# A change to a kernel

A Trainium2 kernel in Tile. Each change is traced through the code before it is run; then its result is given, and at the end why.

## The reference

~~~python
import math
import jax, jax.numpy as jnp
from jax import lax
import numpy as np
D_MODEL = 1024
BATCH = 1
SEQ = 1024
DEPTH = 1
DA_HEADS = 4
DA_HEAD_DIM = 64
DA_Q_BLOCK = 128
SW_HEADS = 8
SW_KV_HEADS = 2
SW_HEAD_DIM = 64
SW_WINDOW = 128
D_FF = 2816
CONV_WIDTH = 3
EPS = 1e-6
NEG_INF = -1e30
N_BRANCHES = 2
DA_QK_WIDTH = DA_HEADS * 2 * DA_HEAD_DIM
DA_V_WIDTH = DA_HEADS * 2 * DA_HEAD_DIM
SW_Q_WIDTH = SW_HEADS * SW_HEAD_DIM
SW_KV_WIDTH = SW_KV_HEADS * SW_HEAD_DIM
IN_SPLITS = (DA_QK_WIDTH, DA_QK_WIDTH, DA_V_WIDTH, SW_Q_WIDTH, SW_KV_WIDTH, SW_KV_WIDTH, D_MODEL, D_MODEL)
IN_COLS = 3 * DA_QK_WIDTH + SW_Q_WIDTH + 2 * SW_KV_WIDTH + N_BRANCHES * D_MODEL
kernel_name = "hybrid_diffattn_swa_sinks_convffn"
def rmsnorm(x, w):
    xf = x.astype(jnp.float32)
    y = xf * lax.rsqrt(jnp.mean(xf * xf, axis=-1, keepdims=True) + EPS)
    return (y * w.astype(jnp.float32)).astype(x.dtype)
def alibi_slopes(n_heads):
    h = jnp.arange(1, n_heads + 1, dtype=jnp.float32)
    return jnp.exp2(-8.0 * h / n_heads)
def split_cols(proj):
    idx = []
    acc = 0
    for w in IN_SPLITS[:-1]:
        acc += w
        idx.append(acc)
    return jnp.split(proj, idx, axis=-1)
def diff_attention(q, k, v, lam, lam_init, subln_w):
    B, S, _ = q.shape
    H, d = DA_HEADS, DA_HEAD_DIM
    nb = S // DA_Q_BLOCK
    q = q.reshape(B, S, H, 2, d)
    k = k.reshape(B, S, H, 2, d)
    v = v.reshape(B, S, H, 2 * d)
    slopes = alibi_slopes(H)
    qb = jnp.moveaxis(q.reshape(B, nb, DA_Q_BLOCK, H, 2, d), 1, 0)
    key_pos = jnp.arange(S)
    scale = d ** -0.5
    def block(args):
        q_blk, i = args
        s = jnp.einsum('bqhcd,bshcd->bhcqs', q_blk, k, preferred_element_type=jnp.float32) * scale
        q_pos = i * DA_Q_BLOCK + jnp.arange(DA_Q_BLOCK)
        dist = q_pos[:, None] - key_pos[None, :]
        logits = s - slopes[:, None, None, None] * dist.astype(jnp.float32)
        logits = jnp.where(dist >= 0, logits, NEG_INF)
        p = jax.nn.softmax(logits, axis=-1)
        a = p[:, :, 0] - lam * p[:, :, 1]
        return jnp.einsum('bhqs,bshe->bqhe', a.astype(v.dtype), v)
    o = lax.map(block, (qb, jnp.arange(nb)))
    o = jnp.moveaxis(o, 0, 1).reshape(B, S, H, 2 * d)
    o = rmsnorm(o, subln_w) * (1.0 - lam_init)
    return o.reshape(B, S, H * 2 * d)
def sliding_window_attention(q, k, v, sinks):
    B, S, _ = q.shape
    W, KVH, d = SW_WINDOW, SW_KV_HEADS, SW_HEAD_DIM
    G = SW_HEADS // KVH
    nb = S // W
    qb = q.reshape(B, nb, W, KVH, G, d)
    def windows(t):
        tb = t.reshape(B, nb, W, KVH, d)
        tpad = jnp.concatenate([jnp.zeros_like(tb[:, :1]), tb], axis=1)
        return jnp.concatenate([tpad[:, :-1], tpad[:, 1:]], axis=2)
    kw, vw = windows(k), windows(v)
    s = jnp.einsum('bnqkgd,bnskd->bnkgqs', qb, kw, preferred_element_type=jnp.float32) * (d ** -0.5)
    q_loc = jnp.arange(W) + W
    k_loc = jnp.arange(2 * W)
    dist = q_loc[:, None] - k_loc[None, :]
    key_abs = jnp.arange(nb)[:, None] * W + k_loc[None, :] - W
    valid = ((dist >= 0) & (dist < W))[None, :, :] & (key_abs >= 0)[:, None, :]
    slopes = alibi_slopes(SW_HEADS).reshape(KVH, G)
    logits = s - slopes[:, :, None, None] * dist.astype(jnp.float32)
    logits = jnp.where(valid[None, :, None, None], logits, NEG_INF)
    sink = jnp.broadcast_to(sinks.astype(jnp.float32).reshape(KVH, G, 1, 1), logits.shape[:-1] + (1,))
    p = jax.nn.softmax(jnp.concatenate([logits, sink], axis=-1), axis=-1)[..., :-1]
    o = jnp.einsum('bnkgqs,bnskd->bnqkgd', p.astype(v.dtype), vw)
    return o.reshape(B, S, KVH * G * d)
def conv_ffn(xn, w_up, conv_w, conv_b, w_down):
    S = xn.shape[1]
    u = xn @ w_up
    upad = jnp.pad(u, ((0, 0), (CONV_WIDTH - 1, 0), (0, 0)))
    c = conv_b
    for j in range(CONV_WIDTH):
        c = c + upad[:, j:j + S] * conv_w[j]
    gate, val = jnp.split(c, 2, axis=-1)
    return (jax.nn.silu(gate) * val) @ w_down
def setup_inputs(seed: int = 0) -> dict:
    key = jax.random.key(seed)
    ks = jax.random.split(key, 18)
    f32 = jnp.float32
    nrm = lambda k, shape, s: jax.random.normal(k, shape, f32) * s
    return {
        "x": nrm(ks[0], (BATCH, SEQ, D_MODEL), 1.0),
        "norm_mix_w": 1.0 + nrm(ks[1], (DEPTH, D_MODEL), 0.02),
        "w_in": nrm(ks[2], (DEPTH, D_MODEL, IN_COLS), D_MODEL ** -0.5),
        "lambda_q1": nrm(ks[3], (DEPTH, DA_HEAD_DIM), 0.1),
        "lambda_k1": nrm(ks[4], (DEPTH, DA_HEAD_DIM), 0.1),
        "lambda_q2": nrm(ks[5], (DEPTH, DA_HEAD_DIM), 0.1),
        "lambda_k2": nrm(ks[6], (DEPTH, DA_HEAD_DIM), 0.1),
        "subln_w": 1.0 + nrm(ks[7], (DEPTH, 2 * DA_HEAD_DIM), 0.02),
        "sinks": nrm(ks[8], (DEPTH, SW_HEADS), 0.5),
        "w_br_da": nrm(ks[9], (DEPTH, DA_V_WIDTH, D_MODEL), DA_V_WIDTH ** -0.5),
        "w_br_sw": nrm(ks[10], (DEPTH, SW_Q_WIDTH, D_MODEL), SW_Q_WIDTH ** -0.5),
        "w_mix_out": nrm(ks[11], (DEPTH, D_MODEL, D_MODEL), D_MODEL ** -0.5),
        "norm_ffn_w": 1.0 + nrm(ks[12], (DEPTH, D_MODEL), 0.02),
        "w_up": nrm(ks[13], (DEPTH, D_MODEL, 2 * D_FF), D_MODEL ** -0.5),
        "conv_w": nrm(ks[14], (DEPTH, CONV_WIDTH, 2 * D_FF), CONV_WIDTH ** -0.5),
        "conv_b": nrm(ks[15], (DEPTH, 2 * D_FF), 0.02),
        "w_down": nrm(ks[16], (DEPTH, D_FF, D_MODEL), D_FF ** -0.5),
        "norm_final_w": 1.0 + nrm(ks[17], (D_MODEL,), 0.02),
    }
def reference(x, norm_mix_w, w_in, lambda_q1, lambda_k1, lambda_q2, lambda_k2, subln_w, sinks,
              w_br_da, w_br_sw, w_mix_out, norm_ffn_w, w_up, conv_w, conv_b, w_down, norm_final_w):
    for l in range(DEPTH):
        lam_init = 0.8 - 0.6 * math.exp(-0.3 * l)
        xn = rmsnorm(x, norm_mix_w[l])
        proj = xn @ w_in[l]
        da_q, da_k, da_v, sw_q, sw_k, sw_v, g_da, g_sw = split_cols(proj)
        lam = (jnp.exp(jnp.sum(lambda_q1[l].astype(jnp.float32) * lambda_k1[l].astype(jnp.float32)))
               - jnp.exp(jnp.sum(lambda_q2[l].astype(jnp.float32) * lambda_k2[l].astype(jnp.float32)))
               + lam_init)
        y_da = diff_attention(da_q, da_k, da_v, lam, lam_init, subln_w[l])
        y_sw = sliding_window_attention(sw_q, sw_k, sw_v, sinks[l])
        merged = jax.nn.sigmoid(g_da) * (y_da @ w_br_da[l]) + jax.nn.sigmoid(g_sw) * (y_sw @ w_br_sw[l])
        x = x + merged @ w_mix_out[l]
        xn = rmsnorm(x, norm_ffn_w[l])
        x = x + conv_ffn(xn, w_up[l], conv_w[l], conv_b[l], w_down[l])
    return rmsnorm(x, norm_final_w)
_drawn_inputs = setup_inputs
def setup_inputs(seed=0):
    import zlib
    import numpy as np
    out = dict(_drawn_inputs(seed))
    spreads = {}
    factors = {'norm_mix_w': 3.219,
     'lambda_q1': 4.548,
     'lambda_k1': 3.298,
     'lambda_q2': 64.0,
     'subln_w': 6.116,
     'sinks': 32.133,
     'norm_ffn_w': 4.194,
     'conv_b': 4.136,
     'norm_final_w': 8.241}
    for name, (base, spread) in spreads.items():
        noise = np.random.default_rng([zlib.crc32(name.encode()), seed]).standard_normal(out[name].shape)
        drawn = base * np.exp(spread * noise) if base else spread * noise
        out[name] = __import__('jax').numpy.asarray(drawn.astype(out[name].dtype))
    for name, factor in factors.items():
        out[name] = (out[name] * factor).astype(out[name].dtype)
    return out
~~~

## The kernel

This version passes the check below. Parts that the changes do not touch are left out, as marked.

~~~python
import math
from contextlib import ExitStack, nullcontext
import numpy as np
import concourse.bass as bass
import concourse.tile as tile
from concourse import mybir
from concourse.masks import make_identity
F32 = mybir.dt.float32
F32R = mybir.dt.float32r
AF = mybir.ActivationFunctionType
ALU = mybir.AluOpType
PSUM = bass.MemoryType.PSUM
DRAM = bass.MemoryType.DRAM
P = 128
D = 1024
T = 1024
KC = D // P
NB = T // P
H2 = 512
DFF = 2816
NF = DFF // P
# ... lines 22 to 31 left out
C_NM, C_NF, C_NO, C_CB, C_CW, C_SUB, C_QS, C_SINK, C_LAM = 0, 8, 16, 24, 68, 200, 201, 205, 213
NVEC = C_LAM + 256
class Trunk:
# ... lines 35 to 42 left out
        self.hs, self.defer, self.late = {}, [], []
# ... lines 44 to 46 left out
    def tl(self, pool, shape, tag, dt=F32, **kw):
        return pool.tile(shape, dt, tag=tag, name=self.name(tag), **kw)
# ... lines 49 to 51 left out
    def ahead(self, n):
        while len(self.wq) < n and self.wsrc and (self.wsrc[0][1] != "pair" or self.uw):
# ... lines 54 to 59 left out
            elif nk == "pair":
                first, skip = eng or (False, 0)
# ... lines 62 to 67 left out
    def sum_pair(self, src, first=False, idle=None):
# ... lines 69 to 74 left out
        tt = nc.gpsimd.tensor_tensor
# ... lines 76 to 80 left out
    def split_pair(self, g, v, sa, sb, skip=0, end=4):
# ... lines 82 to 107 left out
    def mm3_both(self, ps, w, act, kcs=range(KC), late=(), o=0):
# ... lines 109 to 114 left out
    def mm3(self, ps, w, act, half, kcs=range(KC), first=True, last=True, o=0):
# ... lines 116 to 128 left out
    def rstd_cols(self, ssq_ps, n, width):
# ... lines 130 to 132 left out
        rs = self.tl(self.st, [P, 8], "rs")
        self.pow = nc.gpsimd.tensor_tensor(rs[:, :n], ms[:, :n], self.mhalf[:, :n], ALU.pow)
        return rs
    def spread(self, ps, rs, b0, n=4):
        for b in range(n):
            self.nc.tensor.transpose(ps[:, b * P:(b + 1) * P], rs[:, b0 + b:b0 + b + 1].to_broadcast([P, P]), self.ident)
    def run(self):
        nc, tc = self.nc, self.tc
        with ExitStack() as ctx:
# ... lines 142 to 144 left out
            self.cp = ctx.enter_context(tc.tile_pool(name="cp", bufs=1))
            self.st = ctx.enter_context(tc.tile_pool(name="st", bufs=4))
# ... lines 147 to 153 left out
            self.vecs = self.cp.tile([P, NVEC], F32, name="vecs")
# ... lines 155 to 157 left out
            self.rstd = self.cp.tile([P, T], F32, name="rstd")
# ... lines 159 to 165 left out
            self.xp = self.xctx.enter_context(tc.tile_pool(name="xp", bufs=1, side="right", reuse_waits="tile"))
# ... lines 167 to 169 left out
            self.psS = self.pctx.enter_context(tc.tile_pool(name="psS", bufs=2, space=PSUM, reuse_waits="tile"))
            self.psG = self.pctx.enter_context(tc.tile_pool(name="psG", bufs=2, space=PSUM, reuse_waits="tile"))
            self.psT = self.pctx.enter_context(tc.tile_pool(name="psT", bufs=2, space=PSUM, reuse_waits="tile"))
            gctx = ExitStack()
            self.gpool = gctx.enter_context(tc.tile_pool(name="gp", bufs=2, reuse_waits="tile"))
# ... lines 175 to 202 left out
    def project(self):
# ... lines 204 to 207 left out
        with ExitStack() as ctx:
            e = ctx.enter_context
            psA = self.psT = e(tc.tile_pool(name="psA", bufs=8, space=PSUM, reuse_waits="tile"))
            tx = e(tc.tile_pool(name="tx", bufs=1, side="right", reuse_waits="tile"))
            self.uw = e(tc.tile_pool(name="uwa", bufs=2, reuse_waits="tile"))
            self.sfp = e(tc.tile_pool(name="sfa", bufs=2, reuse_waits="tile")), "sf"
# ... lines 214 to 217 left out
            bank = lambda: self.tl(psA, [P, H2], "t")
# ... lines 219 to 237 left out
            with tc.tile_pool(name="xrp", bufs=6, reuse_waits="tile") as xrp:
                def load(kc, cuts=((0, T),)):
                    x = xr[kc] = self.tl(xrp, [P, T], "xr")
                    for a, b in cuts:
                        nc.sync.dma_start(x[:, a:b], self.xT[kc, :, a:b])
                        if not ws:
                            ws.append(self.load_w(*self.wsrc.pop(0)))
                        nc.scalar.mul(self.xh[kc][:, a:b], x[:, a:b], wcol(kc))
                        nc.vector.scalar_tensor_tensor(self.xl[kc][:, a:b], x[:, a:b], wcol(kc), self.xh[kc][:, a:b].bitcast(F32), ALU.mult, ALU.subtract)
                    for n in range(len(ws)):
                        blocks(n, [kc])
                def square(kc):
# ... lines 250 to 252 left out
                    else:
                        sq = self.tl(self.sfp[0], [P, T], "sf")
                        nc.scalar.activation(sq, x, AF.Square)
                        nc.vector.tensor_tensor(acc, acc, sq, ALU.add)
                    nc.scalar.mul(x, x, wcol(kc))
                wcol = lambda kc: self.vecs[:, C_NM + kc:C_NM + kc + 1]
                for i, kc in enumerate(rows[:6]):
                    load(kc, ((0, H2), (H2, T)) if i == 0 else ((0, T),))
                    if i in (1, 3):
                        ws.append(self.load_w(*self.wsrc.pop(0), pool=(self.uw, "sh", "sl") if i == 3 else None))
# ... lines 263 to 270 left out
                ssq = bank()
                self.col_sums(ssq, [acc], NB, 0)
                rs = self.rstd_cols(ssq, 8, D)
                wg = self.next_w()
                pg = [bank()]
                for hf in range(2):
                    self.mm3(pg[0], wg, self.xact, 0, *((range(5), True, False), (range(5, KC), False, True))[hf])
                    self.spread(ssq, rs, hf * 4)
                    nc.vector.tensor_copy(self.rstd[:, hf * H2:(hf + 1) * H2], ssq)
                parts(0)
                for k in range(1, 4):
                    if k == 3:
                        us = [self.tl(xrp, [P, T], "xr") for _ in range(3)]
                        for hf in range(2):
                            for u, hv in zip(us, ps):
                                cols = slice(hf * H2, (hf + 1) * H2)
                                nc.vector.tensor_tensor(u[:, cols], hv[hf], self.rstd[:, cols], ALU.mult)
                    diffs(k)
                    parts(k)
                pg.append(bank())
                self.mm3(pg[1], wg, self.xact, 1)
                for m, u in zip(self.plain, us):
                    self.keep(m, u, (xrp, "xr"))
            self.B = {}
            for k in range(4):
                for n, (t, half, kc) in {"B11": (None, 0, k), "B21": (None, 0, k + 4), "B22": (None, 1, k + 4),
                                         "T1": (0, 0, k), "T3": (0, 1, k), "T4": (1, 0, k), "T2": (1, 1, k)}.items():
                    hl = self.xact(kc, half) if t is None else [x[:, half * H2:(half + 1) * H2] for x in ts[k][t]]
                    self.B[n, k] = tuple(hl)
            tp = e(tc.tile_pool(name="tpa", bufs=1, reuse_waits="tile"))
            for m in self.plain[3:]:
                for hf, p in enumerate(pg):
                    g = self.tl(tp, [P, H2], ("u3", "u4")[hf])
                    nc.scalar.copy(g, p)
                    nc.scalar.dma_start(self.gd[m - 18, :, hf * H2:(hf + 1) * H2], g)
                if m == self.plain[3]:
                    with tc.issue_after(self.pow.ins):
                        wg, pg = self.next_w(), [bank() for _ in range(2)]
                    for hf in range(2):
                        self.mm3(pg[hf], wg, self.xact, hf)
            prods = (("P1", "A11", "B11"), ("P2", "A12", "B21"), ("P5", "S1", "T1"), ("P7", "S3", "T3"), ("P3", "S4", "B22"),
                     ("P6", "S2", "T2"), ("P4", "A22", "T4"))
            for j, ms in enumerate(self.pairs):
                w = self.next_w()
                pp = {}
                for name, a, b in (prods[i] for i in ((0, 1, 4, 2, 3, 5, 6) if j == 0 else (0, 1, 2, 5, 3, 4, 6))):
                    pp[name] = bank()
                    self.product(pp[name], w[a], b)
                us = [self.tl(tp, [P, T], "us", bufs=3) for _ in range(2)]
                self.recombine(pp, us, tp, 0)
                for m, u in zip(ms, us):
                    if self.kind[m] == "g":
                        nc.sync.dma_start(self.gd[m - 18], u)
                    else:
                        nc.gpsimd.tensor_tensor(u, u, self.rstd, ALU.mult)
                        self.keep(m, u, (tp, "hi"))
        self.uw = None
    def recombine(self, ps, us, tp, o):
        nc = self.nc
        c11, c12, c21, c22 = (us[w][:, o + hf * H2:o + (hf + 1) * H2] for w in range(2) for hf in range(2))
        s1, u2, u3, u4 = (self.tl(tp, [P, H2], n, bufs=1) for n in ("s1", "u2", "u3", "u4"))
        tt = nc.vector.tensor_tensor
        nc.scalar.copy(s1, ps["P1"])
        tt(c11, ps["P2"], s1, ALU.add)
        tt(u2, ps["P6"], s1, ALU.add)
        tt(u3, ps["P7"], u2, ALU.add)
        tt(c22, ps["P5"], u3, ALU.add)
# ... lines 338 to 368 stand in the diff
            nc.sync.dma_start(self.qd[m, 0], u)
            return
        hi = self.tl(to[0], [P, T], to[1], F32R)
        if self.kind[m] == "q":
            s = -0.125 * 4.0 ** (m + 1) if m < 4 else self.vecs[:, C_QS + m - 12:C_QS + m - 11]
            nc.scalar.mul(hi, u, s)
            nc.vector.scalar_tensor_tensor(u.bitcast(F32R), u, s, hi.bitcast(F32), ALU.mult, ALU.subtract)
        else:
            nc.scalar.copy(hi, u)
            nc.vector.tensor_tensor(u.bitcast(F32R), u, hi.bitcast(F32), ALU.subtract)
        nc.sync.dma_start(self.qd[m, 0], hi.bitcast(F32))
        nc.sync.dma_start(self.qd[m, 1], u)
    def attention(self):
        nc, tc = self.nc, self.tc
        with ExitStack() as ctx:
            e = ctx.enter_context
            self.ap = e(tc.tile_pool(name="ap", bufs=1, side="right", reuse_waits="tile"))
            self.fpool = e(tc.tile_pool(name="fyp", bufs=1, side="right", reuse_waits="tile"))
# ... lines 387 to 389 left out
            for c in range(2):
                a = C_LAM + 128 * c
                nc.vector.tensor_tensor(lt, self.vecs[:, a:a + 64], self.vecs[:, a + 64:a + 128], ALU.mult)
                nc.vector.tensor_reduce(ls[:, c:c + 1], lt, axis=mybir.AxisListType.X, op=ALU.add)
# ... lines 394 to 398 left out
            nc.vector.tensor_scalar(self.nsink, self.vecs[:, C_SINK:C_SINK + 8], -1.0, None, ALU.mult)
            self.subw = self.cp.tile([P, 1], F32, name="subw")
            nc.vector.tensor_scalar(self.subw, self.vecs[:, C_SUB:C_SUB + 1], 1.0 - LAM_INIT, None, ALU.mult)
            self.bias = ap.tile([P, T + 256], F32, name="bias")
            nc.sync.dma_start(self.bias, self.bias_d)
            later = []
# ... lines 405 to 407 left out
            for u in range(6):
                if st is None:
# ... lines 410 to 412 left out
                elif u == 4:
# ... lines 414 to 416 left out
                for i in range(NB):
# ... lines 418 to 430 left out
                    if later:
                        later.pop(0)()
                st = None
                if u < 4:
                    later = self.da_norm(u, y)
            self.flush(0)
    def store(self, dst, src):
        self.stores.append((dst, src))
    def flush(self, keep):
        while len(self.stores) > keep:
            self.nc.scalar.dma_start(*self.stores.pop(0))
    def back_half(self, m, hf):
        if hf == 0:
            self.pw = self.next_w()
        ps = self.tl(self.psG, [P, H2], "g")
        self.mm3(ps, self.pw, self.xact, hf)
        g = self.tl(self.gpool, [P, H2], "g", bufs=2)
        self.nc.scalar.copy(g, ps)
        self.nc.scalar.dma_start(self.gd[m - 18, :, hf * H2:(hf + 1) * H2], g)
    def q_stacks(self, u):
        r = []
        for m in ((u,), (12, 13), (14, 15))[max(u - 3, 0)]:
            for c in range(2):
                a, b = slice(c * 64, c * 64 + 64), slice(64 - c * 64, 128 - c * 64)
                s = self.tl(self.ap, [P, T], "u", F32R, bufs=11)
                for part, to in enumerate((a, b)):
                    self.nc.sync.dma_start(s[to].bitcast(F32), self.qd[m, part, a])
                r.append(s)
        return r
    def k_stack(self, m, c):
        r = []
        for part in range(2):
            t = self.tl(self.ap, [P, T], "u", F32R, bufs=11)
            for to in range(2):
                self.nc.sync.dma_start(t[64 * to:64 * to + 64].bitcast(F32), self.qd[m, part, c * 64:c * 64 + 64])
            r.append(t)
# ... lines 467 to 490 left out
        for part in range(2):
# ... lines 492 to 529 left out
        ps = self.tl(self.psT, [P, H2], "t")
# ... lines 531 to 537 left out
    def da_norm(self, h, y):
        nc, ap = self.nc, self.ap
        sqs, s0 = [], self.s0
        for hf in range(2):
            sqs.append(self.tl(ap, [P, H2], "sq", bufs=1))
            nc.scalar.activation(sqs[hf], y[:, hf * H2:(hf + 1) * H2], AF.Square)
            if hf == 0:
                ssq = self.tl(self.psT, [P, H2], "t")
                self.col_sums(ssq, sqs, 4, 0)
        box = []
        def sums():
# ... lines 549 to 553 left out
            rs = self.rstd_cols(t, 8, P)
            nc.gpsimd.tensor_tensor(rs, rs, r0, ALU.mult)
            box.append(rs)
        def half(hf):
            ps = self.tl(self.psT, [P, H2], "t")
            self.spread(ps, box[0], hf * 4)
            yy = y[:, hf * H2:(hf + 1) * H2]
            nc.vector.scalar_tensor_tensor(yy, yy, self.subw, ps, ALU.mult, ALU.mult)
            if hf == 1:
                self.store(self.yd[h], y)
# ... lines 564 to 596 left out
        self.last = nc.vector.reciprocal(s[:, 3, :], s[:, 2, :])
# ... lines 598 to 625 left out
    def rest(self, gctx):
        nc, tc = self.nc, self.tc
        with ExitStack() as ctx:
# ... lines 629 to 631 left out
            with gctx, ExitStack() as bctx:
                yrp = bctx.enter_context(tc.tile_pool(name="yrp", bufs=4, reuse_waits="tile"))
                yp = bctx.enter_context(tc.tile_pool(name="yp", bufs=1, reuse_waits="tile"))
                bp = bctx.enter_context(tc.tile_pool(name="bp", bufs=2, reuse_waits="tile"))
                parts = []
                for c in range(8):
# ... lines 638 to 640 left out
                    parts.append(self.split(*(yp.tile([P, T], F32R, name=f"y{p}{c}") for p in "hl"), r))
# ... lines 642 to 645 left out
                mp = mctx.enter_context(tc.tile_pool(name="mp", bufs=1, side="right", reuse_waits="tile"))
                for m in range(KC):
                    w = self.next_w()
                    gs = []
                    for br in range(2):
                        g = self.tl(bp, [P, T], "gr", bufs=4)
                        nc.sync.dma_start(g, self.gd[8 * br + m])
                        i = nc.gpsimd.tensor_tensor(g, g, self.rstd, ALU.mult)
                        if m == 0:
                            tc.add_manual_dep(i.ins, self.last.ins.name, mybir.DependencyInfo(mybir.DependencyClass.Sync, mybir.DependencyReason.DATA),
                                              reason="softmax first")
                        with tc.issue_after(self.hi.ins) if br else nullcontext():
                            nc.scalar.activation(g, g, AF.Sigmoid)
                        gs.append(g)
                    ps = self.tl(self.psS, [P, T], "sc")
                    self.mm3_both(ps, w, yact[0], range(4))
                    nc.vector.tensor_tensor(gs[0], gs[0], ps, ALU.mult)
                    for hf in range(2):
# ... lines 664 to 666 left out
                        nc.vector.tensor_tensor(g, g, ps, ALU.mult)
                    (nc.vector if m == KC - 1 else nc.gpsimd).tensor_tensor(gs[0], gs[0], gs[1], ALU.add)
                    a = mp.tile([P, T], F32R, name=f"mh{m}")
                    b = mp.tile([P, T], F32R, name=f"ml{m}")
                    nc.scalar.copy(a, gs[0])
                    nc.vector.tensor_tensor(b, gs[0], a.bitcast(F32), ALU.subtract)
                    mh.append(a)
                    ml.append(b)
# ... lines 675 to 677 left out
    def split(self, hi, lo, src, eng=None):
        self.nc.scalar.copy(hi, src)
        self.lo = (eng or self.nc.vector).tensor_tensor(lo, src, hi.bitcast(F32), ALU.subtract)
        return hi, lo
    def mix(self, mh, ml, mctx):
        nc, tc = self.nc, self.tc
        self.fctx = ExitStack()
        self.cpl = self.fctx.enter_context(tc.tile_pool(name="cpl", bufs=2, reuse_waits="tile"))
        self.xctx2 = ExitStack()
        xc = self.xctx2.enter_context(tc.tile_pool(name="xc", bufs=1, reuse_waits="tile"))
        self.B = {}
        xt = {(n, k, p): xc.tile([P, w], F32R, name=f"{n}_{k}{p}") for n, w in (("B11", H2), ("B21", H2), ("T13", T), ("B22", H2)) for k in range(4) for p in "hl"}
        self.sfp = self.xctx2.enter_context(tc.tile_pool(name="sfp", bufs=2, reuse_waits="tile")), "sf"
        self.t42 = [self.tl(self.cpl, [P, T], "c") for _ in range(2)] + [self.tl(self.sfp[0], [P, T], "t42", bufs=1)]
        acc = self.rstd
        mact = lambda kc, hf: (mh[kc][:, hf * H2:(hf + 1) * H2], ml[kc][:, hf * H2:(hf + 1) * H2])
        self.tctx = ExitStack()
        xtp = self.tctx.enter_context(tc.tile_pool(name="xtp", bufs=2, reuse_waits="tile"))
        xw = {}
        for i, m in enumerate(self.mix_order):
# ... lines 698 to 703 left out
            nc.vector.tensor_tensor(x2, x2, ps, ALU.add)
            self.store(self.x2d[m], x2)
            xw[m] = self.tl(xtp, [P, T], "xw")
            nc.scalar.mul(xw[m], x2, self.vecs[:, C_NF + m:C_NF + m + 1])
            if i == 0:
                nc.scalar.activation(acc, x2, AF.Square)
            if i == 6:
                pair = self.sum_pair(self.wsrc.pop(0)[0], True)
            if i % 2:
                self.operands(xt, xtp, xw, i // 2)
            for hf in range(2 if i else 0):
                sq = self.tl(xtp, [P, H2], "t", bufs=3)
                nc.scalar.activation(sq, x2[:, hf * H2:(hf + 1) * H2], AF.Square)
                nc.gpsimd.tensor_tensor(acc[:, hf * H2:(hf + 1) * H2], acc[:, hf * H2:(hf + 1) * H2], sq, ALU.add)
        self.flush(0)
        mctx.close()
        self.pctx.close()
        return pair
    def operands(self, xt, xtp, xw, k):
        tt = self.nc.vector.tensor_tensor
        (b11, b12), (b21, b22) = ([xw[kc][:, hf * H2:(hf + 1) * H2] for hf in range(2)] for kc in (k, k + 4))
        def put(name, t):
            hi, lo = self.split(xt[name, k, "h"], xt[name, k, "l"], t)
            if name == "T13":
                self.B["T1", k], self.B["T3", k] = ((hi[:, c], lo[:, c]) for c in (slice(0, H2), slice(H2, T)))
            else:
                self.B[name, k] = hi, lo
        put("B11", b11)
        put("B21", b21)
        put("B22", b22)
        if k == 3:
            self.t42.append(xw[k + 4])
# ... lines 736 to 738 left out
        put("T13", xw[k])
        tt(t2, b22, b11, ALU.subtract)
        tt(t4, b21, t2, ALU.subtract)
    def product(self, ps, a, b, ks=range(4), first=True, last=True, skip=False):
        nc = self.nc
        ks = list(ks)
        ah, al = a
        for n, k in enumerate(ks):
            bh, bl = self.B[b, k]
            nc.tensor.matmul(ps, ah[:, k, :], bh, start=first and n == 0, stop=False, skip_group_check=skip)
            nc.tensor.matmul(ps, ah[:, k, :], bl, start=False, stop=False, skip_group_check=skip)
            nc.tensor.matmul(ps, al[:, k, :], bh, start=False, stop=last and n == len(ks) - 1, skip_group_check=skip)
    def hidden(self, pair):
# ... lines 752 to 766 stand in the diff
                    for name, a, b in prods[:5]:
                        ps[name] = self.tl(psF, [P, H2], "t")
                        self.product(ps[name], w[a], b, range(3), last=False)
                    for k in range(4):
                        hi, lo = self.split(*(xc2.tile([P, T], F32R, name=f"T42_{k}{p}") for p in "hl"), self.t42[k])
# ... lines 772 to 778 stand in the diff
                            self.col_sums(ssq, [self.rstd], NB, 0)
                            with tc.high_priority(400):
                                rs = self.rstd_cols(ssq, 8, D)
                if j == NF - 1:
                    with tc.high_priority(50):
                        for k, r in enumerate(raw):
                            for hf in range(2):
# ... lines 786 to 802 stand in the diff
                        self.uw = None
                        self.open_down()
# ... lines 805 to 831 stand in the diff
        self.hrp = self.dctx.enter_context(tc.tile_pool(name="hrp", bufs=HR, reuse_waits="tile"))
        self.hp = self.dctx.enter_context(tc.tile_pool(name="hp", bufs=HP, reuse_waits="tile"))
        self.nh = 0
    def raw_h(self, j, hf, eng=None):
        r = self.tl(self.hrp, [P, H2], "hr")
        self.load = (eng or self.nc.sync).dma_start(r, self.hd[j, :, hf * H2:(hf + 1) * H2])
        return r
    def parts_h(self, src):
        h = self.tl(self.hp if self.nh % (HP + HPB) < HP else self.hpb, [P, 2, H2], "h", F32R)
        self.nh += 1
        return self.split(h[:, 0], h[:, 1], src)
    def load_h(self, j, hf, eng=None):
        self.hs[hf, j] = self.parts_h(self.raw_h(j, hf, eng))
    def sums_h(self, k):
        b11, b12, b22, b21 = (self.raw_h(N1 + j, hf) for j, hf in ((k, 0), (k, 1), (k + 4, 1), (k + 4, 0)))
        tt = self.nc.vector.tensor_tensor
        tt(b11, b12, b11, ALU.subtract)
        self.B["T1", k] = self.parts_h(b11)
        tt(b12, b22, b12, ALU.subtract)
        tt(b22, b22, b11, ALU.subtract)
        self.B["T2", k] = self.parts_h(b22)
# ... lines 853 to 880 stand in the diff
            e = ctx.enter_context
            psD = self.psD = e(tc.tile_pool(name="psD", bufs=4, space=PSUM, reuse_waits="tile"))
            xp = e(tc.tile_pool(name="x3p", bufs=1, side="right", reuse_waits="tile"))
# ... lines 884 to 889 stand in the diff
            x3 = xp.tile([P, KC, T], F32, name="x3")
            col = lambda m, hf: x3[:, m, hf * H2:(hf + 1) * H2]
            def mms(ps, w, hf, js, a=0, b=H2, each=None):
                for n, j in enumerate(js):
                    h, l = (t[:, a:b] for t in self.hs[hf, j])
                    for i, (v, x) in enumerate(((w[0], h), (w[0], l), (w[1], h))):
                        nc.tensor.matmul(ps, v[:, n, :], x, start=n == i == 0, stop=n == len(js) - 1 and i == 2)
                    if each:
                        each(n)
            preps = [lambda j=j, hf=hf: self.load_h(j, hf) for j in range(N1 // 2, N1) for hf in range(2)]
            def one(name, k, j, hf):
                self.B[name, k] = self.parts_h(self.raw_h(N1 + j, hf))
            preps += [lambda k=k, n=n, o=o, hf=hf: one(n, k, k + o, hf) for n, o, hf in (("B11", 0, 0), ("B21", 4, 0), ("B22", 4, 1)) for k in range(4)]
# ... lines 903 to 905 left out
            for i, (m, c) in enumerate(self.pieces):
# ... lines 907 to 911 left out
                for hf in range(2):
                    if c == 0:
                        pss[m, hf] = bank(hf)
# ... lines 915 to 922 left out
                for _ in range(n if i < 2 else 1):
                    if preps:
                        preps.pop(0)()
                if i in DEFER:
                    self.defer.pop(0)(lo)
                if i in STORE:
                    with tc.issue_after(self.load.ins):
                        self.late.pop(0)()
                if i == len(self.pieces) - 1:
                    sums.pop(0)()
                if c == 1:
                    for hf in range(m < 4, 2):
                        x = col(m, hf)
                        tt(x, x, pss[m, hf], ALU.add)
            assert not preps
            ys = []
            for m in range(4):
                wh, wl = self.next_w()
                y, ps = bank(1), pss[m, 0]
                ys.append(y)
                self.product(y, (wh[:, 0:4], wl[:, 0:4]), "B11", skip=True)
                self.product(ps, (wh[:, 4:8], wl[:, 4:8]), "B21", first=False)
                for p in (y, ps):
                    tt(col(m, 0), col(m, 0), p, ALU.add)
                if sums:
                    sums.pop(0)()
            late = [(hf, j) for hf in range(2) for j in range(N1 + 8, NF)]
            for m, y in enumerate(ys):
                w = self.next_w()
                ps = bank(0)
                self.product(ps, w["S1"], "T1")
                for x in (col(m, 1), col(m + 4, 1)):
                    tt(x, x, ps, ALU.add)
                self.product(y, w["S2"], "T2", first=False, skip=True)
                tt(col(m, 1), col(m, 1), y, ALU.add)
                ps = bank(0)
                self.product(ps, w["S4"], "B22")
                tt(col(m, 1), col(m, 1), ps, ALU.add)
                self.product(y, w["S3"], "T3", first=False, skip=True)
                for hf in range(2):
                    tt(col(m + 4, hf), col(m + 4, hf), y, ALU.add)
                ps = bank(0)
                self.product(ps, w["A22"], "T4")
                tt(col(m + 4, 0), col(m + 4, 0), ps, ALU.subtract)
                for _ in range(4):
                    hf, j = late.pop(0)
                    self.load_h(j, hf)
            acc = self.tl(self.uw, [P, 2, H2], "sh")
            js = range(N1 + 8, NF)
            q = H2 // 2
            def evac(ps, m, hf, a=0, b=H2):
                x = x3[:, m, hf * H2 + a:hf * H2 + b]
                tt(x, x, ps, ALU.add)
# ... lines 976 to 978 left out
                if m and (m < KC - 1 or not hf):
                    tt(sum_, sum_, sq, ALU.add)
                nc.scalar.mul(x, x, self.vecs[:, C_NO + m:C_NO + m + 1])
                return sq
            tail = []
            for hf in range(2):
                for m in range(KC if hf == 0 else KC - 2):
                    w = self.next_w()
                    ps = bank(m % 2)
                    mms(ps, w, hf, js)
                    evac(ps, m, hf)
                    for _ in range(1 if m < 4 else len(tail)):
# ... lines 991 to 1006 left out
    def last_norm(self, psD, sqs, x3, t0, a, b, pieces):
        nc = self.nc
        n, box = (b - a) // P, []
        def sums():
            ssq = self.tl(psD, [P, H2], "d")
            self.col_sums(ssq, sqs, n, 0)
            box.append(self.rstd_cols(ssq, n, D))
        def spread():
# ... lines 1015 to 1018 left out
            rs = self.rstd[:, t0 + a:t0 + b]
            nc.scalar.copy(rs, ps2[:, :b - a])
            box.extend((ps, rs))
        def scale(i):
            ps, rs = box[1:]
# ... lines 1024 to 1029 left out
        def rest():
            spread()
            for i in range(len(pieces)):
                scale(i)
# ... lines 1034 to 1046 left out
def kernel(x, norm_mix_w, w_in, lambda_q1, lambda_k1, lambda_q2, lambda_k2, subln_w, sinks,
# ... lines 1048 to 1055 left out
    cw = a(conv_w)[0].reshape(3, 2 * NF, P).transpose(2, 1, 0).reshape(P, -1)
    vecs = np.concatenate(
        [_cols(a(norm_mix_w)[0]), _cols(a(norm_ffn_w)[0]), _cols(a(norm_final_w)), _cols(a(conv_b)[0]), cw,
         a(subln_w)[0].reshape(P, 1), qs, rep(sinks), rep(lambda_q1), rep(lambda_k1), rep(lambda_q2), rep(lambda_k2)], 1)
    ins = {
# ... lines 1061 to 1071 left out
    for name, v in ins.items():
        arrays[f"in_{name}"] = v
        args.append(nc.dram_tensor(f"in_{name}", v.shape, mybir.dt.from_np(v.dtype), kind="ExternalInput").ap())
# ... lines 1075 to 1080 left out
~~~

## The check

Each version is built for the chip and then run in the instruction-level simulator with its race detector on. The run must end, and the outputs must be finite and agree with the reference within bounds. A version can fail by a data race, a semaphore race, a deadlock, NaN or inf, wrong values, a read of memory that it has not written, or a refusal by the build. The simulator fills memory that was never written with NaN and refuses most reads of bytes that still belong to an earlier tile. Tile gives a tile its slot at its first write; tiles of one tag take their slots in the order in which the code first writes them, while other ready work may be reordered; a deadlock over slots is found when the kernel is built.

## Change 1, to the kernel above

~~~diff
--- before.py
+++ after.py
@@ -338,31 +338,6 @@
         tt(u4, ps["P5"], u2, ALU.add)
         tt(c12, ps["P3"], u4, ALU.add)
         tt(c21, ps["P4"], u3, ALU.add)
-    def seven(self, pool, w, tp, o, between):
-        nc = self.nc
-        part = lambda t, hf: t[:, o + hf * H2:o + (hf + 1) * H2]
-        s1, u2, u3 = (self.tl(tp, [P, H2], n, bufs=1) for n in ("s1", "u2", "u3"))
-        tt = nc.vector.tensor_tensor
-        a, b, c, d = (self.tl(pool, [P, H2], "t") for _ in range(4))
-        self.product(a, w["A11"], "B11", skip=True)
-        nc.scalar.copy(s1, a)
-        self.product(b, w["S2"], "T2")
-        tt(u2, b, s1, ALU.add)
-        self.product(c, w["S3"], "T3", skip=True)
-        tt(u3, c, u2, ALU.add)
-        between(0)
-        us1 = self.tl(tp, [P, T + o], "us", bufs=3)
-        self.product(d, w["S1"], "T1", skip=True)
-        tt(part(us1, 1), d, u3, ALU.add)
-        between(1)
-        us0 = self.tl(tp, [P, T + o], "us", bufs=3)
-        self.product(a, w["A12"], "B21", first=False, skip=True)
-        nc.scalar.copy(part(us0, 0), a)
-        self.product(c, w["A22"], "T4", first=False, skip=True)
-        tt(part(us1, 0), c, u2, ALU.add)
-        self.product(d, w["S4"], "B22", first=False, skip=True)
-        tt(part(us0, 1), d, u2, ALU.add)
-        return us0, us1
     def keep(self, m, u, to):
         nc = self.nc
         if self.kind[m] == "v":
@@ -752,15 +727,15 @@
         nc, tc = self.nc, self.tc
         with ExitStack() as ctx:
             e = ctx.enter_context
-            psF = e(tc.tile_pool(name="psF", bufs=8, space=PSUM, reuse_waits="tile"))
-            self.psT = psF
+            psF = self.psT = e(tc.tile_pool(name="psF", bufs=7, space=PSUM, reuse_waits="tile"))
+            self.psC = None
             xc2 = e(tc.tile_pool(name="xc2", bufs=1, side="right", reuse_waits="tile"))
             self.uw = e(tc.tile_pool(name="uw", bufs=3, side="right", reuse_waits="tile"))
             prods = (("P1", "A11", "B11"), ("P2", "A12", "B21"), ("P5", "S1", "T1"), ("P7", "S3", "T3"),
                      ("P3", "S4", "B22"), ("P6", "S2", "T2"), ("P4", "A22", "T4"))
             with tc.high_priority(400):
                 w0 = self.split_pair(*pair)
-            ready, pend = {}, []
+            ready, rest = {}, None
             for j in range(NF):
                 w, ps = ready.pop(j) if j else (w0, {})
                 if j == 0:
@@ -772,7 +747,7 @@
                         self.B["T4", k], self.B["T2", k] = ((hi[:, c], lo[:, c]) for c in (slice(0, H2), slice(H2, T)))
                     self.tctx.close()
                     tp = e(tc.tile_pool(name="tp", bufs=2, side="right", reuse_waits="tile"))
-                    ssq = self.tl(psF, [P, H2], "t")
+                    ssq = self.tl(psF, [P, H2], "s", bufs=1)
                     for n, (name, a, b) in enumerate(prods[:5]):
                         self.product(ps[name], w[a], b, (3,), first=False)
                         if n == 4:
@@ -786,17 +761,16 @@
                                 h = self.tl(self.uw, [P, 2, H2], ("sh", "sl", "rv", "rv", "sh", "sl")[2 * k + hf], F32R, **({"bufs": 2} if k == 1 else {}))
                                 self.hs[hf, k] = self.split(h[:, 0], h[:, 1], r[:, hf * H2:(hf + 1) * H2])
                         lo = self.lo
-                if 1 < j < NF - 1:
-                    us = self.seven(psF, w, tp, 2, lambda i: pend.pop(0)())
-                else:
-                    for f in pend:
-                        f()
-                    pend = []
-                    for name, a, b in (prods[i] for i in ((0, 1, 2, 5, 3, 6, 4) if j else range(7))):
+                if j == 0:
+                    for name, a, b in prods:
                         if name not in ps:
                             ps[name] = self.tl(psF, [P, H2], "t")
                             self.product(ps[name], w[a], b)
                     us = [self.tl(tp, [P, T + 2], "us", bufs=3) for _ in range(2)]
+                    self.recombine(ps, us, tp, 2)
+                else:
+                    us, last = self.chain(w, ps or self.begin(psF, w), tp, rest)
+                    rest = last
                     if j == NF - 1:
                         self.defer.pop(0)(lo)
                         self.xctx2.close()
@@ -805,27 +779,72 @@
                         self.deep = True
                         with tc.high_priority(100):
                             self.ahead(2)
-                    self.recombine(ps, us, tp, 2)
+                        rest()
                 if j < NF - 1:
                     w, ps = ready[j + 1] = self.next_w(), {}
                     if j == NF - 2:
                         raw = [self.tl(self.sfp[0], [P, T], "t42", bufs=1)] + [self.tl(self.sfp[0], [P, T], "sf") for _ in range(2)]
                         for k, r in enumerate(raw):
                             nc.sync.dma_start(r, self.hd[k])
-                    for name, a, b in prods[:2 if j == 0 else 0]:
-                        ps[name] = self.tl(psF, [P, H2], "t")
-                        self.product(ps[name], w[a], b)
                 if j == 0:
+                    ps.update(self.begin(psF, w))
+                    self.product(ps["d"], w["S1"], "T1")
                     for hf in range(2):
-                        sp = self.tl(psF, [P, H2], "t")
+                        sp = self.tl(psF, [P, H2], "s", bufs=1)
                         self.spread(sp, rs, hf * 4)
                         nc.scalar.copy(self.rstd[:, hf * H2:(hf + 1) * H2], sp)
-                for w in range(2):
-                    f = lambda after=None, j=j, w=w, us=us: self.glu(j, w, us[w], tp, after)
-                    if j + w < NF - 1:
-                        pend.append(f)
+                if j:
+                    self.psC = [self.tl(psF, [P, H2], "s", bufs=1), self.tl(psF, [P, H2], "t")]
+                first, second = (lambda after=None, j=j, w=w, us=us: self.glu(j, w, us[w], after, j > 0) for w in range(2))
+                if j == NF - 1:
+                    self.defer += [first, second]
+                else:
+                    first()
+                    if j == NF - 2:
+                        self.defer.append(second)
+                    elif j == 0:
+                        second()
                     else:
-                        self.defer.append(f)
+                        rest = lambda last=last, second=second: (last(), second())
+    def begin(self, pool, w):
+        ps = {n: self.tl(pool, [P, H2], "t") for n in "adbc"}
+        self.product(ps["a"], w["A11"], "B11", skip=True)
+        self.nc.scalar.copy(ps["b"], ps["a"])
+        return ps
+    def chain(self, w, ps, tp, rest):
+        nc = self.nc
+        tt = nc.vector.tensor_tensor
+        a, b, c, d = (ps[n] for n in "abcd")
+        us = [None, None]
+        def half(r, hf):
+            if us[r] is None:
+                us[r] = self.tl(tp, [P, T + 2], "us", bufs=3)
+            return us[r][:, 2 + hf * H2:2 + hf * H2 + H2], self.rstd[:, hf * H2:(hf + 1) * H2]
+        def scaled(r, hf, p):
+            u, rs = half(r, hf)
+            tt(u, p, rs, ALU.mult)
+        def summed(r, hf, p):
+            u, rs = half(r, hf)
+            tt(u, p, s5, ALU.add)
+            nc.gpsimd.tensor_tensor(u, u, rs, ALU.mult)
+        if rest:
+            rest()
+        self.product(b, w["S2"], "T2", first=False, skip=True)
+        nc.scalar.copy(c, b)
+        if rest:
+            self.product(d, w["S1"], "T1")
+        s5 = self.tl(tp, [P, H2], "s1", bufs=1)
+        nc.scalar.copy(s5, d)
+        self.product(a, w["A12"], "B21", first=False, skip=True)
+        scaled(0, 0, a)
+        self.product(c, w["S3"], "T3", first=False, skip=True)
+        summed(1, 1, c)
+        self.product(b, w["S4"], "B22", first=False, skip=True)
+        summed(0, 1, b)
+        def last():
+            self.product(c, w["A22"], "T4", first=False, skip=True)
+            scaled(1, 0, c)
+        return us, last
     def open_down(self):
         tc = self.tc
         self.dctx = ExitStack()
@@ -853,28 +872,37 @@
         self.B["T3", k] = self.parts_h(b12)
         tt(b21, b22, b21, ALU.subtract)
         self.B["T4", k] = self.parts_h(b21)
-    def glu(self, j, w, us, tp, after):
-        nc = self.nc
-        c = self.conv(j + w * NF, us, tp, after)
+    def glu(self, j, w, us, after, scaled):
+        nc = self.nc
         if w == 0:
-            self.c0 = c
+            self.c0 = self.tl(self.cpl, [P, T], "c")
+        for c, a, b in self.conv(j + w * NF, us, after, scaled):
+            g = self.c0[:, a:b]
+            if w == 0:
+                nc.scalar.activation(g, c, AF.Silu)
+            else:
+                nc.vector.tensor_tensor(g, g, c, ALU.mult)
+        if w == 0:
             return
-        nc.scalar.activation(self.c0, self.c0, AF.Silu)
-        nc.vector.tensor_tensor(self.c0, self.c0, c, ALU.mult)
         store = lambda c0=self.c0: nc.sync.dma_start(self.hd[j], c0)
         self.late.append(store) if after is not None else store()
-    def conv(self, m, us, tp, after=None):
+    def conv(self, m, us, after, scaled):
         nc = self.nc
         nc.gpsimd.memset(us[:, 0:2], 0.0)
-        i = (nc.vector if m % NF == 0 else nc.gpsimd).tensor_tensor(us[:, 2:], us[:, 2:], self.rstd, ALU.mult)
-        if after is not None:
-            self.tc.add_manual_dep(i.ins, after.ins.name, mybir.DependencyInfo(mybir.DependencyClass.Sync, mybir.DependencyReason.DATA), reason="later")
-        c = self.tl(self.cpl, [P, T], "c")
+        if not scaled:
+            (nc.vector if m % NF == 0 else nc.gpsimd).tensor_tensor(us[:, 2:], us[:, 2:], self.rstd, ALU.mult)
         cw = [self.vecs[:, C_CW + 3 * m + k:C_CW + 3 * m + k + 1] for k in range(3)]
-        nc.scalar.activation(c, us[:, 2:], AF.Identity, bias=self.vecs[:, C_CB + m:C_CB + m + 1], scale=cw[2])
-        nc.vector.scalar_tensor_tensor(c, us[:, 1:T + 1], cw[1], c, ALU.mult, ALU.add)
-        nc.vector.scalar_tensor_tensor(c, us[:, 0:T], cw[0], c, ALU.mult, ALU.add)
-        return c
+        for a, b in ((0, H2), (H2, T)) if self.psC else ((0, T),):
+            if self.psC:
+                c = self.psC[a // H2]
+            else:
+                c = self.c0 if m < NF else self.tl(self.cpl, [P, T], "c")
+            i = nc.scalar.activation(c, us[:, 2 + a:2 + b], AF.Identity, bias=self.vecs[:, C_CB + m:C_CB + m + 1], scale=cw[2])
+            if after is not None:
+                self.tc.add_manual_dep(i.ins, after.ins.name, mybir.DependencyInfo(mybir.DependencyClass.Sync, mybir.DependencyReason.DATA), reason="later")
+            nc.vector.scalar_tensor_tensor(c, us[:, 1 + a:1 + b], cw[1], c, ALU.mult, ALU.add)
+            nc.vector.scalar_tensor_tensor(c, us[:, a:b], cw[0], c, ALU.mult, ALU.add)
+            yield c, a, b
     def down(self):
         nc, tc = self.nc, self.tc
         with ExitStack() as ctx:
@@ -884,6 +912,7 @@
             self.uw = e(tc.tile_pool(name="uwd", bufs=2, side="right", reuse_waits="tile"))
             self.hpb = e(tc.tile_pool(name="hpb", bufs=HPB, side="right", reuse_waits="tile"))
             self.sfp = self.cpl, "c"
+            self.psC = None
             self.B = {}
             tt = nc.vector.tensor_tensor
             bank = lambda n: self.tl(psD, [P, H2], "dy"[n])
~~~

### Trace

1. Hunks in the diff's order.
- `seven` is removed.
- `psF` goes from 8 buffers to 7, and tag "s" with `bufs=1` is added. `psC` is introduced. `ssq` and `sp` move to tag "s".
- `hidden` uses `recombine` for j=0 only, and `begin`/`chain` for j=1..21. `rest` carries the last product into the next trip.
- `begin` and `chain` are new. ScalarE seeds banks `b` and `c`, and matmuls accumulate onto the seeds.
- `glu`/`conv` work per half in PSUM (`psC`) or whole in `cpl`; `conv` becomes a generator.
- `down` sets `self.psC = None`.

2. PSUM space. Tag "t" takes 7 slots of [P,512] fp32, 2 KiB each, and "s" takes 1. That is 8 banks, exactly 16 KiB per partition, as before.

3. Algebra against `recombine`.
- `a`=P1 and `b`=copy of P1; `b` += S2·T2 gives u2.
- `c`=copy of u2; `c` += S3·T3 gives u3. `d`=P5, so `s5`=P5.
- `a` += A12·B21 is c11, to `us[0]` half 0.
- `c`+`s5` = u3+P5 = c22, to `us[1]` half 1.
- `b` += S4·B22, plus `s5`, is u2+P3+P5 = c12, to `us[0]` half 1.
- `last`: `c` += A22·T4 is u3+P4 = c21, to `us[1]` half 0.
All four match. Each is multiplied by its half of `rstd` once, and `conv` skips its multiply when `scaled` is `j > 0`. For j=0, `recombine` leaves the values unscaled and `conv` multiplies.

4. Does `self.product(b, w["S2"], "T2", first=False, skip=True)` add to the ScalarE seed, or overwrite it? The Trainium skill's PSUM page says ScalarE writes neither set nor clear the written bits, and that a matmul without the first flag adds only where the bit is set. The bits therefore have to come from an earlier tile of that slot.
- At j=0 seven "t" tiles are written: P1, P2, P5, P7, P3, then P6, P4. Each is a full 512-column product with `start` true on its first matmul, so all seven slots have every bit set.
- Later writers of "t" slots are full products, which leave bits set, and ScalarE/VectorE writes (the seeds and those through `psC[1]`), which leave them alone.
- The dangerous writers are `col_sums` (few columns) and `spread` (four 128-column transposes, each clearing the bank). In `hidden` both now use tag "s", whose slot is never seeded.
Every seeded bank hence has its bits set at j=1, at a middle trip and at j=21. The seed covers all 512 columns, so no stale data is added.

5. Could the copy into `c` be overtaken by the next accumulation into `b`? `nc.scalar.copy(c, b)` reads `b`; the S4 product writes it later in code order. Tile tracks that WAR and the RAW on both seeds, and its bank tracker serializes two engines on one bank. Closed.

6. Slots of "t".
- j=1 writes a, b, d at the end of trip 0 and c in `chain`.
- From j=2 to j=20 the order is a, b, c, d, then `psC[1]`: five per trip.
- When `begin` at j=10 writes a and b, only c(9) and `psC[1]`(9) remain for later code: four live. `rest()` finishes c(9) and the conv before c(10) and d(10) are written. At most six of seven are needed.
- In round-robin order, a(10) would take d(8)'s slot and b(10) would take `psC[1]`(8)'s, both finished in `chain` of j=9.
No cycle.

7. Tag "s": ssq, sp, sp, then one `psC[0]` per trip. `psC[0]`(j) is first written by `first()` of j, after `second` of j-1 ran at the start of `chain` j. `second` reads `self.psC` when it runs, and that is still the pair of its own trip. At j=21 `defer.pop(0)(lo)` runs the second half of 20 before the pair is replaced. The pair made at j=21 is never written, since `down` sets None before the deferred calls; it takes no slot.

8. Tag "us", three slots.
- At j=10: `us[1]`(9) is consumed in `rest()` before both tiles of 10 are written.
- At j=21: `us[1]`(20) stays for the deferred call, plus two of 21, exactly three.
For j=21 the deferred reads come after `tp` closes, but the removed code deferred the same reads, and the release depends on all accessors.

9. Order of `last` and conv. For j=1..19 `rest` is `(last(), second())`, so c21 is written before its conv. For j=20, `rest=last` runs in `chain` of 21 and its `second` after it. For j=21, `rest()` runs inside the trip; both convs run in `down`. At j=1 `rest` is None, and d was produced at the end of trip 0. At j≥2 `rest` is set, so d is produced before `s5` reads it.

10. Does the late A22 product lose its operands? At j=21 it follows `self.xctx2.close()`. "T4" lies in `xc2`, entered on `ctx`, and the weights, `A22`, lie in `wp`, opened in `run`. Weight lifetime grows by part of a trip: `A22` of w(20) is released after `last` in `chain` 21. The `h` tiles of tag "sh" lie in `uw`, so they do not need that slot, and they delay only the split and `lo`. `last` needs neither, and the second conv of 20, which waits on `lo`, is no input of `last`. No cycle. The exact prefetch lines of `ahead` are left out.

11. `cpl` tag "c", two slots: j=0 takes c0 and c; later trips take only c0. In `down`, c0(21) can use the slot of c0(19), and the final c needs the late store of 20, as before. `self.c0` is replaced only after the preceding second half has used it.

12. Operand legality. `scalar_tensor_tensor(c, us, cw, c)` has one PSUM tensor input; `tt(u, p, s5)` and `tt(g, g, c)` also have one. GpSimd touches only `u`, `rs` and `us`, all SBUF. PSUM writes are fp32. The half at a=512 reads `us[:,512:]`, whose first two columns are the end of half 0, already written; columns 0:2 are set by the memset.

13. Manual dependency: it now sits on the activation, waiting for `lo`, an earlier VectorE split. It points backwards in code order, so it closes no loop of code-order dependencies; the slot waits behind `lo` are those of step 10.

14. Weighing. No printed line gives a fault. The riskiest access is the accumulation onto a ScalarE seed in `b` and `c`. It is closed by the full-bank products of j=0 together with `ssq` and `sp` moving to tag "s". Remaining doubt lies in the left-out weight prefetch and in the never-written `psC` pair. The forecast is a pass.

Verdict before the run: it passes the check (chance of passing: 77 in 100).

### Result

The version passed the check. It also gave the right result on a Trainium2 chip.

## Why change 1 passed

A near version gave wrong values:

~~~text
output 0 (1, 1024, 1024): relative error 6.129e-01 (under 2e-2 is asked for); farthest at (0, 668, 493): -18.143997192382812 for 17.818918228149414
~~~

From that version to this one (the hunks that bear on the fault; 4 others are left out):

~~~diff
--- before.py
+++ after.py
@@ -749,5 +748,5 @@
                     self.tctx.close()
                     tp = e(tc.tile_pool(name="tp", bufs=2, side="right", reuse_waits="tile"))
-                    ssq = self.tl(psF, [P, H2], "t")
+                    ssq = self.tl(psF, [P, H2], "s", bufs=1)
                     for n, (name, a, b) in enumerate(prods[:5]):
                         self.product(ps[name], w[a], b, (3,), first=False)
@@ -771,9 +770,5 @@
                     self.recombine(ps, us, tp, 2)
                 else:
-                    if j == 2:
-                        pctx.close()
-                        psF = self.psT = e(tc.tile_pool(name="psF2", bufs=6, space=PSUM, reuse_waits="tile"))
-                        self.psC = e(tc.tile_pool(name="psC", bufs=1, space=PSUM, reuse_waits="tile"))
-                    us, last = self.chain(psF, w, tp, rest)
+                    us, last = self.chain(w, ps or self.begin(psF, w), tp, rest)
                     rest = last
                     if j == NF - 1:
@@ -792,13 +787,14 @@
                         for k, r in enumerate(raw):
                             nc.sync.dma_start(r, self.hd[k])
-                    for name, a, b in prods[:2 if j == 0 else 0]:
-                        ps[name] = self.tl(psF, [P, H2], "t")
-                        self.product(ps[name], w[a], b)
                 if j == 0:
+                    ps.update(self.begin(psF, w))
+                    self.product(ps["d"], w["S1"], "T1")
                     for hf in range(2):
-                        sp = self.tl(psF, [P, H2], "t")
+                        sp = self.tl(psF, [P, H2], "s", bufs=1)
                         self.spread(sp, rs, hf * 4)
                         nc.scalar.copy(self.rstd[:, hf * H2:(hf + 1) * H2], sp)
-                first, second = (lambda after=None, j=j, w=w, us=us: self.glu(j, w, us[w], after, j > 1) for w in range(2))
+                if j:
+                    self.psC = [self.tl(psF, [P, H2], "s", bufs=1), self.tl(psF, [P, H2], "t")]
+                first, second = (lambda after=None, j=j, w=w, us=us: self.glu(j, w, us[w], after, j > 0) for w in range(2))
                 if j == NF - 1:
                     self.defer += [first, second]
@@ -807,35 +803,46 @@
                     if j == NF - 2:
                         self.defer.append(second)
-                    elif j < 2:
+                    elif j == 0:
                         second()
                     else:
                         rest = lambda last=last, second=second: (last(), second())
-    def chain(self, pool, w, tp, rest):
-        nc = self.nc
-        bank = lambda: self.tl(pool, [P, H2], "t")
+    def begin(self, pool, w):
+        ps = {n: self.tl(pool, [P, H2], "t") for n in "adbc"}
+        self.product(ps["a"], w["A11"], "B11", skip=True)
+        self.nc.scalar.copy(ps["b"], ps["a"])
+        return ps
+    def chain(self, w, ps, tp, rest):
+        nc = self.nc
+        tt = nc.vector.tensor_tensor
+        a, b, c, d = (ps[n] for n in "abcd")
         us = [None, None]
-        def put(r, hf, ps):
+        def half(r, hf):
             if us[r] is None:
                 us[r] = self.tl(tp, [P, T + 2], "us", bufs=3)
-            a = hf * H2
-            nc.vector.tensor_tensor(us[r][:, 2 + a:2 + a + H2], ps, self.rstd[:, a:a + H2], ALU.mult)
-        a, b, c, d = (bank() for _ in range(4))
-        self.product(a, w["A11"], "B11", skip=True)
-        nc.scalar.copy(b, a)
+            return us[r][:, 2 + hf * H2:2 + hf * H2 + H2], self.rstd[:, hf * H2:(hf + 1) * H2]
+        def scaled(r, hf, p):
+            u, rs = half(r, hf)
+            tt(u, p, rs, ALU.mult)
+        def summed(r, hf, p):
+            u, rs = half(r, hf)
+            tt(u, p, s5, ALU.add)
+            nc.gpsimd.tensor_tensor(u, u, rs, ALU.mult)
         if rest:
             rest()
         self.product(b, w["S2"], "T2", first=False, skip=True)
         nc.scalar.copy(c, b)
+        if rest:
+            self.product(d, w["S1"], "T1")
+        s5 = self.tl(tp, [P, H2], "s1", bufs=1)
+        nc.scalar.copy(s5, d)
         self.product(a, w["A12"], "B21", first=False, skip=True)
-        put(0, 0, a)
+        scaled(0, 0, a)
         self.product(c, w["S3"], "T3", first=False, skip=True)
-        nc.scalar.copy(d, c)
+        summed(1, 1, c)
         self.product(b, w["S4"], "B22", first=False, skip=True)
-        put(0, 1, b)
-        self.product(d, w["S1"], "T1", first=False, skip=True)
-        put(1, 1, d)
+        summed(0, 1, b)
         def last():
             self.product(c, w["A22"], "T4", first=False, skip=True)
-            put(1, 0, c)
+            scaled(1, 0, c)
         return us, last
     def open_down(self):
~~~

The place most easily broken is the second-half sum of the first output. The passing kernel's `recombine` gives c12 as P3 + P5 + u2, by `tt(u4, ps["P5"], u2, ALU.add)` and `tt(c12, ps["P3"], u4, ALU.add)`. In `chain`, `b` holds u2 + P3, and `summed(0, 1, b)` adds P5 through `tt(u, p, s5, ALU.add)`.

The near version ran `put(0, 1, b)` straight after the S4 product. P5 was added only to `d`, so c12 lacked it for j = 2 to 21, in columns 512 to 1023 of the gate. Its message fits: relative error 0.6129, farthest at token 668, in that half. This omission follows from the code on every schedule.

A second risk is closed too. The Trainium skill's PSUM page says ScalarE writes leave the written bits alone, and a matmul without the first flag adds only where a bit is set. The near version put `ssq` and `sp` in tag "t" and then opened `psF2`. A bank last written by `spread` would keep only the last transpose's 128 columns set and lose part of a seed. Whether a seeded bank was such a one is not shown; tag "s" removes the case. The message does not separate the two.

The trace in hindsight. The forecast was right. Step 3 decided it: "`b` += S4·B22, plus `s5`, is u2+P3+P5 = c12" is the sum that the near version lacks. Step 4 supplies the other closure. Its "all seven slots have every bit set" assumes that the seven products of j=0 land in seven different slots, which no printed line fixes.

Step 6 has one false phrase. It says of d(8) and `psC[1]`(8) "both finished in `chain` of j=9". The last read of d(8) is `nc.scalar.copy(s5, d)` in `chain` of j=8; only `psC[1]`(8) ends at j=9.

Steps 6 and 11 guess slot rotation, and step 10 rests on left-out prefetch lines. The pass settles the doubts about prefetch and the never-written pair for this build.

To carry over. When a sum of products is moved from vector adds into PSUM accumulation, expand each output term by term against the old sums. Also check that every bank seeded by ScalarE was last left with its written bits set over all seeded columns.
